# A change to a kernel

A Trainium2 kernel in raw Bass. Each change is traced through the code before it is run; then its result is given, and at the end why.

## The inputs

From the reference program:

~~~python
D_MODEL = 1024
BATCH = 1
SEQ = 1024
DEPTH = 2
DEC_BATCH = 8
DEC_SEQ = 4
PAST_LEN = 8192
PAGE_SIZE = 128
N_EVEN = (DEPTH + 1) // 2
N_ODD = DEPTH // 2
MLA_HEADS = 8
MLA_NOPE = 64
MLA_ROPE = 32
MLA_V = 64
MLA_Q_LORA = 384
MLA_KV_LORA = 256
MLA_WIDTH = MLA_HEADS * MLA_V
MLA_SCALE = (MLA_NOPE + MLA_ROPE) ** -0.5
ROPE_THETA = 10000.0
S5_GROUPS = 32
S5_GROUP_CH = 16
S5_STATE = 64
S5_WIDTH = S5_GROUPS * S5_GROUP_CH
NSA_HEADS = 16
NSA_KV_GROUPS = 2
NSA_REP = NSA_HEADS // NSA_KV_GROUPS
NSA_HEAD_DIM = 64
NSA_WIDTH = NSA_HEADS * NSA_HEAD_DIM
NSA_KV_WIDTH = NSA_KV_GROUPS * NSA_HEAD_DIM
NSA_BLOCK = 64
NSA_TOPK = 16
NSA_WINDOW = 512
NSA_QCHUNK = 64
NSA_SCALE = NSA_HEAD_DIM ** -0.5
FORCED_BONUS = float(NSA_REP + 1)
Q_BLOCK = 128
EPS = 1e-6
EVEN_SIZES = (MLA_Q_LORA, MLA_KV_LORA, MLA_ROPE, MLA_WIDTH, S5_WIDTH, S5_WIDTH)
EVEN_IN = sum(EVEN_SIZES)
ODD_SIZES = (NSA_WIDTH,) + (NSA_KV_WIDTH,) * 6 + (3 * NSA_HEADS, NSA_WIDTH)
ODD_IN = sum(ODD_SIZES)
~~~

The reference program's inputs, by name, type and shape:

~~~text
x_prompt: float32 [1, 1024, 1024]
x_sample: float32 [8, 4, 1024]
cache_mla: float32 [1, 640, 128, 288]
state_s5: float32 [1, 8, 32, 64, 2]
cache_nsa_kv: float32 [1, 640, 128, 4, 2, 64]
state_nsa_win: float32 [1, 8, 512, 2, 2, 64]
page_table: int32 [8, 64]
norm_even: float32 [1, 1024]
w_in_even: float32 [1, 1024, 2208]
mla_g_q: float32 [1, 384]
mla_g_kv: float32 [1, 256]
mla_w_uq: float32 [1, 384, 8, 96]
mla_w_uk: float32 [1, 256, 8, 64]
mla_w_uv: float32 [1, 256, 8, 64]
s5_lambda_re: float32 [1, 32, 64]
s5_lambda_im: float32 [1, 32, 64]
s5_log_dt: float32 [1, 32]
s5_b_re: float32 [1, 32, 64, 16]
s5_b_im: float32 [1, 32, 64, 16]
s5_c_re: float32 [1, 32, 16, 64]
s5_c_im: float32 [1, 32, 16, 64]
s5_d: float32 [1, 32, 16]
s5_w_glu: float32 [1, 512, 512]
s5_b_glu: float32 [1, 512]
w_out_even: float32 [1, 1024, 1024]
norm_odd: float32 [1, 1024]
w_in_odd: float32 [1, 1024, 2864]
nsa_pe_k: float32 [1, 64, 64]
nsa_pe_v: float32 [1, 64, 64]
nsa_phi1_k: float32 [1, 4096, 64]
nsa_phi2_k: float32 [1, 64, 64]
nsa_phi1_v: float32 [1, 4096, 64]
nsa_phi2_v: float32 [1, 64, 64]
w_out_odd: float32 [1, 1024, 1024]
norm_final: float32 [1024]
~~~

## The kernel

This version passes the check below. Parts that the changes do not touch are left out, as marked.

~~~python
from contextlib import ExitStack
import numpy as np
import concourse.bass as bass
import concourse.mybir as mybir
F32 = mybir.dt.float32
I32 = mybir.dt.int32
ALU = mybir.AluOpType
ACT = mybir.ActivationFunctionType
AX = mybir.AxisListType.X
ds = bass.ds
P = 128
D_MODEL, SEQ, DB, DT = 1024, 1024, 8, 4
NS = DB * DT
NTOK = SEQ + NS
NTILE = SEQ // P
# ... lines 16 to 92 left out
        S = {n: cleared(nc, ctx, "ev_s_" + n) for n in names}
# ... lines 94 to 162 left out
                    link = Chain(dve, S["dv"])
                    dve.wait_ge(S["ss"], 1)
                    nc.vector.tensor_scalar(st[:n, 1:2], st[:n, 0:1], 1.0 / D_MODEL, EPS, ALU.mult, ALU.add).then_inc(S["ms"], 1)
                    dve.wait_ge(S["sd"], 1)
                    nc.vector.reciprocal(st[:n, 3:4], st[:n, 2:3]).then_inc(S["rs"], 1)
                    dve.wait_ge(S["rs"], 1)
                    nc.vector.tensor_scalar(h[:n], x[:n], st[:n, 3:4], None, ALU.mult).then_inc(S["rs"], 1)
                    dve.wait_ge(S["T"], 1)
                    for b in range(2):
                        nc.vector.tensor_tensor(hT[:, 4 * b:4 * b + 4, :n], bank[:, b, :4 * n].rearrange("p (k t) -> p k t", k=4),
                                                g[:, 4 * b:4 * b + 4].unsqueeze(2).broadcast_to((P, 4, n)), ALU.mult).then_inc(S["hT"], 1)
                    dve.wait_ge(S["tok"], 1)
                    nc.vector.tensor_copy(low[:n, 0:512], bank[:n, 2, :]).then_inc(S["low"], 1)
                    nc.vector.tensor_copy(low[:n, 512:LOW], bank[:n, 3, 0:LOW - 512]).then_inc(S["low"], 1)
                    dve.wait_ge(S["ss2"], 2)
                    link(nc.vector.tensor_scalar(st[:n, 6:7], st[:n, 4:5], 1.0 / QL, EPS, ALU.mult, ALU.add))
                    nc.vector.tensor_scalar(st[:n, 7:8], st[:n, 5:6], 1.0 / KVL, EPS, ALU.mult, ALU.add).then_inc(S["ms"], 1)
                    dve.wait_ge(S["low"], 2)
                    hr = ROPE // 2
                    x1, x2 = low[:n, QL + KVL:QL + KVL + hr], low[:n, QL + KVL + hr:LOW]
                    nc.vector.tensor_tensor(rt[:n, 0], x1, trig[:n, 0], ALU.mult)
                    nc.vector.tensor_tensor(rt[:n, 1], x2, trig[:n, 1], ALU.mult)
                    nc.vector.tensor_tensor(rt[:n, 2], x1, trig[:n, 1], ALU.mult)
                    link(nc.vector.tensor_tensor(rt[:n, 3], x2, trig[:n, 0], ALU.mult))
                    nc.vector.tensor_tensor(rows[:n, KVL:KVL + hr], rt[:n, 0], rt[:n, 1], ALU.subtract)
                    link(nc.vector.tensor_tensor(rows[:n, KVL + hr:ROW], rt[:n, 2], rt[:n, 3], ALU.add))
                    dve.wait_ge(S["sd"], 2)
                    link(nc.vector.reciprocal(st[:n, 6:8], st[:n, 4:6]))
                    nc.vector.tensor_scalar(cqn[:n], low[:n, 0:QL], st[:n, 6:7], None, ALU.mult).then_inc(S["cqn"], 1)
                    nc.vector.scalar_tensor_tensor(out=rows[:n, 0:KVL], in0=low[:n, QL:QL + KVL], scalar=st[:n, 7:8],
                                                   in1=gkv[:n], op0=ALU.mult, op1=ALU.mult).then_inc(S["rows"], 1)
                    dve.wait_ge(S["fm"], 2)
                    for e in range(4):
                        src = bank[:, 5, e * n:(e + 1) * n]
                        if prompt:
                            nc.vector.tensor_copy(uS[:, e, :].rearrange("p (j k) -> p j k", j=CH), src.rearrange("p (k j) -> p j k", j=CH)).then_inc(S["u"], 1)
                        else:
                            nc.vector.tensor_copy(uS[:, e, :n].rearrange("p (t b) -> p t b", t=DT), src.rearrange("p (b t) -> p t b", t=DT)).then_inc(S["u"], 1)
                    dve.wait_ge(S["T2"], 1)
                    nc.vector.tensor_tensor(cqT[:, :, ds(tok0, n)], bank[:, 7, :3 * n].rearrange("p (k t) -> p k t", k=3),
                                            gq[:].unsqueeze(2).broadcast_to((P, 3, n)), ALU.mult)
                    nc.vector.tensor_copy(ckvT[:, :, ds(tok0, n)], bank[:, 0, :2 * n].rearrange("p (k t) -> p k t", k=2))
                    link(nc.vector.tensor_copy(krT[NOPE:QD, ds(tok0, n)], bank[NOPE:QD, 0, 2 * n:3 * n]))
        with nc.Fori(0, NTILE) as i:
            tile(P, i * P, True, i)
            next_iteration(nc, S.values())
        tile(NS, SEQ, False, None)
def attention(nc, c, block, S, buf, units, qT, kdim):
    bank = c["bank"]
    p, pT, nmax, den, rden = (buf[k] for k in ("p", "pT", "nmax", "den", "rden"))
    n = len(units)
    side = buf.get("side", {})
    def width(u):
        return units[u]["nblk"] * P
    def scores_ps(u):
        return bank[:, 2 * (u % 2):2 * (u % 2) + 2, :].rearrange("p a b -> p (a b)")
    pT_ps = bank[:, 4:6, :].rearrange("p a b -> p (a b)")
    def o_ps(u):
        return bank[:, 6, (u % 2) * HD:(u % 2 + 1) * HD]
    @block.tensor
    def _(pe):
        def scores(u):
            unit = units[u]
            if buf["qk_ready"]:
                pe.wait_ge(S["qk"], buf["qk_ready"])
            if u >= 2:
                pe.wait_ge(S["exp"], u - 1)
            w = width(u)
            for lo in range(0, w, 512):
                hi = min(w, lo + 512)
                t = nc.tensor.matmul(scores_ps(u)[:, lo:hi], qT[:kdim, unit["q0"]:unit["q0"] + P], unit["kT"][:, lo:hi], start=True, stop=True)
            t.then_inc(S["sc"], 1)
        def values(u):
            unit = units[u]
            pe.wait_ge(S["exp"], u + 1)
            if u >= 1:
                pe.wait_ge(S["pT"], u)
            for b in range(unit["nblk"]):
                t = nc.tensor.transpose(pT_ps[:, b * P:(b + 1) * P], p[:, u % 2, b * P:(b + 1) * P], c["ident"][:])
            t.then_inc(S["tr"], 1)
# ... lines 243 to 250 stand in the diff
            t.then_inc(S["pv"], 1)
        buf["pe_before"](pe)
        scores(0)
        for u in range(n):
            if ("pe", u) in side:
                side["pe", u](pe)
            if u + 1 < n:
                scores(u + 1)
            values(u)
            if u >= 1:
                weighted(u - 1)
        weighted(n - 1)
    @block.scalar
    def _(act):
        for u in range(n):
            act.wait_ge(S["mx"], u + 1)
            if u >= 2:
                act.wait_ge(S["tr"], u - 1)
                act.wait_ge(S["rd"], u - 1)
            nc.scalar.activation(p[:, u % 2, :width(u)], scores_ps(u)[:, :width(u)], ACT.Exp, bias=nmax[:, u % 2:u % 2 + 1],
                                 accum_out=den[:, u % 2:u % 2 + 1]).then_inc(S["exp"], 1)
            if ("act", u) in side:
                side["act", u](act)
    @block.vector
    def _(dve):
        link = Chain(dve, S["dv"])
        def maximum(u):
            dve.wait_ge(S["sc"], u + 1)
            for lo, m in units[u]["masks"]:
                link(nc.vector.tensor_tensor(scores_ps(u)[:, lo:lo + P], scores_ps(u)[:, lo:lo + P], m, ALU.add))
# ... lines 281 to 286 stand in the diff
                dve.wait_ge(S["pv"], u - 1)
            nc.vector.tensor_copy(pT[:, u % 2, :width(u)], pT_ps[:, :width(u)]).then_inc(S["pT"], 1)
        def out(u):
            dve.wait_ge(S["pv"], u + 1)
            dve.wait_ge(S["rd"], u + 1)
            units[u]["finish"](o_ps(u), rden[:, u % 2:u % 2 + 1], link).then_inc(S["o"], 1)
        buf["dve_before"](dve, link)
        maximum(0)
        for u in range(n):
            if ("dve", u) in side:
# ... lines 297 to 305 stand in the diff
def mla_prompt(nc, a, d, c, act_t):
    cqT, ckvT, krT, oa, qlat, qrope = (act_t[k] for k in ("cqT", "ckvT", "krT", "oa", "qlat", "qrope"))
    bank = c["bank"]
    with ExitStack() as ctx:
        ctx.callback(nc.all_engine_barrier)
        def sb(name, shape):
            return ctx.enter_context(nc.sbuf_tensor(name, shape, F32))
        cosT = sb("mp_cos", [P, NTOK])
        sinT = sb("mp_sin", [P, NTOK])
        rt = sb("mp_rt", [P, 2, 512])
        wq = sb("mp_wq", [P, 3, QD + ROPE])
        wk = sb("mp_wk", [P, 2, NOPE])
        wkT = sb("mp_wkT", [NOPE, 2, P])
        wv = sb("mp_wv", [P, 2, MV])
        qT = sb("mp_qT", [P, NTOK])
        v = sb("mp_v", [P, NTILE, MV])
        buf = {"p": sb("mp_p", [P, 2, SEQ]), "pT": sb("mp_pT", [P, 2, SEQ]), "nmax": sb("mp_nmax", [P, 2]),
               "den": sb("mp_den", [P, 2]), "rden": sb("mp_rden", [P, 2])}
        S = {n: cleared(nc, ctx, "mp_s_" + n) for n in ["tab", "w", "pre", "ev"] + ATT_SEMS}
        half = ROPE // 2
        with nc.Block() as block:
            @block.sync
            def _(sp):
                sp.dma_start(cosT[NOPE:QD], a["c_rope_cosT"]).then_inc(S["tab"], 16)
                sp.dma_start(sinT[NOPE:QD], a["c_rope_sinT"]).then_inc(S["tab"], 16)
                sp.wait_ge(S["tab"], 32)
        with nc.Fori(0, MH) as h:
            with nc.Block() as block:
                @block.sync
                def _(sp):
                    uq = a["mla_w_uq"][0].rearrange("(k p) h e -> p k h e", p=P)
                    sp.dma_start(wq[:, :, 0:QD], uq[:, :, ds(h, 1), :].rearrange("p k h e -> p k (h e)")).then_inc(S["w"], 16)
                    for lo, src in ((QD, NOPE + half), (QD + half, NOPE)):
                        sp.dma_start(wq[:, :, lo:lo + half], uq[:, :, ds(h, 1), src:src + half].rearrange("p k h e -> p k (h e)")).then_inc(S["w"], 16)
                    for dst, src in ((wk, a["mla_w_uk"]), (wv, a["mla_w_uv"])):
                        sp.dma_start(dst[:], src[0].rearrange("(k p) h e -> p k h e", p=P)[:, :, ds(h, 1), :].rearrange("p k h e -> p k (h e)")).then_inc(S["w"], 16)
                parts = ((0, 512), (512, 512), (SEQ, NS))
                def pe_before(pe):
                    pe.wait_ge(S["w"], 80)
                    for j, (t0, n) in enumerate(parts):
                        for k in range(3):
                            nc.tensor.matmul(bank[:QD, 2 * j, :n], wq[:, k, 0:QD], cqT[:, k, t0:t0 + n], start=k == 0, stop=k == 2)
                        for k in range(3):
                            t = nc.tensor.matmul(bank[NOPE:QD, 2 * j + 1, :n], wq[:, k, QD:QD + ROPE], cqT[:, k, t0:t0 + n], start=k == 0, stop=k == 2)
                        t.then_inc(S["pre"], 1)
                    for i in range(NTILE):
                        for k in range(2):
                            t = nc.tensor.matmul(bank[:, 6, i * MV:(i + 1) * MV], ckvT[:, k, i * P:(i + 1) * P], wv[:, k, :], start=k == 0, stop=k == 1)
                    for k in range(2):
                        t = nc.tensor.transpose(bank[:NOPE, 7, k * P:(k + 1) * P], wk[:, k, :], c["ident"][:])
                    t.then_inc(S["pre"], 1)
                    pe.wait_ge(S["ev"], 2)
                    for j in range(2):
                        for k in range(2):
                            t = nc.tensor.matmul(bank[:NOPE, 2 * j, :], wk[:, k, :], ckvT[:, k, j * 512:(j + 1) * 512], start=k == 0, stop=k == 1)
                        t.then_inc(S["pre"], 1)
                    pe.wait_ge(S["ev"], 5)
                    for k in range(2):
                        t = nc.tensor.matmul(bank[:, 4, k * NS:(k + 1) * NS], wkT[:, k, :], qT[:NOPE, SEQ:NTOK], start=True, stop=True)
                    t.then_inc(S["pre"], 1)
                def dve_before(dve, link):
                    for j, (t0, n) in enumerate(parts):
                        dve.wait_ge(S["pre"], j + 1)
                        nc.vector.tensor_scalar(qT[:NOPE, t0:t0 + n], bank[:NOPE, 2 * j, :n], MLA_SCALE, None, ALU.mult)
                        nc.vector.scalar_tensor_tensor(out=rt[NOPE:QD, 0, :n], in0=bank[NOPE:QD, 2 * j, :n], scalar=MLA_SCALE,
                                                       in1=cosT[NOPE:QD, t0:t0 + n], op0=ALU.mult, op1=ALU.mult)
                        link(nc.vector.scalar_tensor_tensor(out=rt[NOPE:QD, 1, :n], in0=bank[NOPE:QD, 2 * j + 1, :n], scalar=MLA_SCALE,
                                                            in1=sinT[NOPE:QD, t0:t0 + n], op0=ALU.mult, op1=ALU.mult))
                        nc.vector.tensor_tensor(qT[NOPE:QD, t0:t0 + n], rt[NOPE:QD, 0, :n], rt[NOPE:QD, 1, :n], ALU.add).then_inc(S["ev"], 1)
                        dve.wait_ge(S["ev"], j + 1)
                    dve.wait_ge(S["pre"], 4)
                    nc.vector.tensor_copy(v[:].rearrange("p i e -> p (i e)"), bank[:, 6, :]).then_inc(S["ev"], 1)
                    nc.vector.tensor_copy(wkT[:].rearrange("p k e -> p (k e)"), bank[:NOPE, 7, 0:2 * P]).then_inc(S["ev"], 1)
                    for j in range(2):
                        dve.wait_ge(S["pre"], 5 + j)
                        nc.vector.tensor_copy(krT[:NOPE, j * 512:(j + 1) * 512], bank[:NOPE, 2 * j, :]).then_inc(S["qk"], 1)
                    dve.wait_ge(S["pre"], 7)
                    link(nc.vector.tensor_copy(qlat[:, :, ds(h, 1), :].rearrange("p k h t -> p k (h t)"), bank[:, 4, 0:2 * NS].rearrange("p (k t) -> p k t", k=2)))
                    nc.vector.tensor_copy(qrope[NOPE:QD, ds(h, 1), :].rearrange("p h t -> p (h t)"), qT[NOPE:QD, SEQ:NTOK]).then_inc(S["qk"], 1)
                def finish(i):
# ... lines 386 to 424 left out
        S = {n: cleared(nc, ctx, "ms_s_" + n) for n in names}
# ... lines 426 to 787 left out
        S = {n: cleared(nc, ctx, "sp_s_" + n) for n in names}
# ... lines 789 to 890 left out
        S = {n: cleared(nc, ctx, "ss_s_" + n) for n in names}
# ... lines 892 to 971 left out
        S = {n: cleared(nc, ctx, "eo_s_" + n) for n in names}
# ... lines 973 to 1076 left out
        S = {n: cleared(nc, ctx, "op_s_" + n) for n in names}
# ... lines 1078 to 1204 left out
        S = {n: cleared(nc, ctx, "cm_s_" + n) for n in names}
# ... lines 1206 to 1330 left out
def nsa_prompt(nc, a, d, c, o):
    kv, ksT, kwT, gate, kcp, vcp, oall = (o[k] for k in ("kv", "ksT", "kwT", "gate", "kcp", "vcp", "oall"))
    bank = c["bank"]
    NC = 2 * NTILE
    with ExitStack() as ctx:
        ctx.callback(nc.all_engine_barrier)
        def sb(name, shape):
            return ctx.enter_context(nc.sbuf_tensor(name, shape, F32))
        qT = sb("np_q", [P, SEQ])
        gh = sb("np_gh", [P, 3, NTILE])
        cmask = sb("np_cmask", [P, NTILE, NC])
        sc = sb("np_sc", [P, NTILE, NC])
        cm = sb("np_cm", [P, 3, NTILE])
        pcT = sb("np_pcT", [P, SEQ])
        coef = sb("np_coef", [P, 2])
        buf = {"p": sb("np_p", [P, 2, SEQ]), "pT": sb("np_pT", [P, 2, SEQ]), "nmax": sb("np_nmax", [P, 2]),
               "den": sb("np_den", [P, 2]), "rden": sb("np_rden", [P, 2])}
        s_tab = cleared(nc, ctx, "np_s_tab")
        s_zero = cleared(nc, ctx, "np_s_zero")
        S = {n: cleared(nc, ctx, "np_s_" + n) for n in ["q", "cs", "cx", "ce", "cp", "ct", "ctt", "cv"] + ATT_SEMS}
        with nc.Block() as block:
            @block.sync
            def _(sp):
                sp.dma_start(cmask[:], a["c_cmask"]).then_inc(s_tab, 16)
                sp.wait_ge(s_zero, 2)
                for gg in range(NG):
                    sp.dma_start(kcp[HD:HD + 1, gg, :], a["c_cpos"]).then_inc(s_tab, 16)
                sp.wait_ge(s_tab, 48)
            @block.vector
            def _(dve):
                nc.vector.memset(qT[HD:HQ], 0.0).then_inc(s_zero, 1)
                nc.vector.memset(kcp[HD:HQ], 0.0).then_inc(s_zero, 1)
                nc.vector.memset(pcT[:], 0.0).then_inc(s_zero, 1)
                dve.wait_ge(s_zero, 3)
        for gg in range(NG):
            with nc.Fori(gg * NR, (gg + 1) * NR) as h:
                with nc.Block() as block:
                    @block.sync
                    def _(sp):
                        sp.dma_start(qT[:HD, :], d["qT"][ds(h * HD, HD), 0:SEQ]).then_inc(S["q"], 16)
                        sp.dma_start(qT[HD:HD + 1, :], a["c_slope"][ds(h, 1), :]).then_inc(S["q"], 16)
                    def pe_before(pe):
                        pe.wait_ge(S["q"], 32)
                        for i in range(NTILE):
                            t = nc.tensor.matmul(bank[:, 7, i * NC:(i + 1) * NC], qT[:HQ, i * P:(i + 1) * P], kcp[:HQ, gg, :], start=True, stop=True)
                        t.then_inc(S["cs"], 1)
                    def dve_before(dve, link):
                        link(nc.vector.tensor_copy(gh[:], gate[:, 0:NTILE, :].rearrange("p i (b h) -> p b i h", b=3)[:, :, :, ds(h, 1)].rearrange("p b i h -> p b (i h)")))
                    def cmp_max(dve, link):
                        V = nc.vector
                        dve.wait_ge(S["cs"], 1)
                        link(V.tensor_tensor(sc[:], bank[:, 7, 0:NTILE * NC].rearrange("p (i n) -> p i n", i=NTILE), cmask[:], ALU.add))
                        link(V.tensor_reduce(cm[:, 0], sc[:], AX, ALU.max))
                        link(V.tensor_scalar(cm[:, 0], cm[:, 0], -1e20, None, ALU.max))
                        V.tensor_tensor(sc[:], sc[:], cm[:, 0].unsqueeze(2).broadcast_to((P, NTILE, NC)), ALU.subtract).then_inc(S["cx"], 1)
                    def cmp_exp(act):
                        act.wait_ge(S["cx"], 1)
                        nc.scalar.activation(sc[:], sc[:], ACT.Exp).then_inc(S["ce"], 1)
                    def cmp_norm(dve, link):
                        V = nc.vector
                        dve.wait_ge(S["ce"], 1)
                        link(V.tensor_reduce(cm[:, 1], sc[:], AX, ALU.add))
                        link(V.tensor_scalar(cm[:, 1], cm[:, 1], 1e-30, None, ALU.max))
                        link(V.reciprocal(cm[:, 2], cm[:, 1]))
                        link(V.tensor_tensor(cm[:, 2], cm[:, 2], gh[:, 0], ALU.mult))
                        V.tensor_tensor(sc[:], sc[:], cm[:, 2].unsqueeze(2).broadcast_to((P, NTILE, NC)), ALU.mult).then_inc(S["cp"], 1)
                    def cmp_turn(half):
                        def f(pe):
                            pe.wait_ge(S["cp"], 1)
                            if half:
                                pe.wait_ge(S["ctt"], 1)
                            for i in range(4):
                                t = nc.tensor.transpose(bank[:NC, 7, i * P:(i + 1) * P], sc[:, 4 * half + i, :], c["ident"][:])
                            t.then_inc(S["ct"], 1)
                        return f
                    def cmp_turned(half):
                        def f(dve, link):
                            dve.wait_ge(S["ct"], half + 1)
                            nc.vector.tensor_copy(pcT[:NC, half * 512:(half + 1) * 512], bank[:NC, 7, :]).then_inc(S["ctt"], 1)
                        return f
                    def cmp_values(pe):
                        pe.wait_ge(S["ctt"], 2)
                        for i in range(NTILE):
                            for lo in range(0, P, HD):
                                t = nc.tensor.matmul(bank[lo:lo + HD, 7, i * HD:(i + 1) * HD], pcT[:, i * P + lo:i * P + lo + HD], vcp[:, gg * HD:(gg + 1) * HD], start=True, stop=True)
                        t.then_inc(S["cv"], 1)
                    def cmp_add(dve, link):
                        dve.wait_ge(S["cv"], 1)
                        dve.wait_ge(S["o"], NTILE)
# ... lines 1420 to 1426 stand in the diff
                            dst = oall[:, i, ds(h * HD, HD)]
                            if branch == 1:
                                return nc.vector.tensor_scalar(dst, o_ps, coef[:, 0:1], None, ALU.mult)
                            return nc.vector.scalar_tensor_tensor(out=dst, in0=o_ps, scalar=coef[:, 0:1], in1=dst, op0=ALU.mult, op1=ALU.add)
                        return f
                    units = []
                    for i in range(NTILE):
                        units.append({"q0": i * P, "nblk": i + 1, "kT": ksT[:HQ, gg, :], "masks": [(i * P, c["causal"][:])], "finish": finish(i, 1),
                                      "v": lambda b: kv[:, b, 3 * KVW + gg * HD:3 * KVW + (gg + 1) * HD]})
                    for i in range(NTILE):
                        b0 = max(0, i - WIN // P)
                        masks = [((i - b0) * P, c["causal"][:])] + ([(0, c["winlow"][:])] if i >= WIN // P else [])
                        units.append({"q0": i * P, "nblk": i - b0 + 1, "kT": kwT[:HQ, gg, b0 * P:], "masks": masks, "finish": finish(i, 2),
                                      "v": lambda b, b0=b0: kv[:, b0 + b, 5 * KVW + gg * HD:5 * KVW + (gg + 1) * HD]})
                    buf.update(pe_before=pe_before, dve_before=dve_before, qk_ready=0, side=side)
                    attention(nc, c, block, S, buf, units, qT, HQ)
                next_iteration(nc, S.values())
def nsa_sample(nc, a, d, c, o):
    kTs, kcT, vc = (o[k] for k in ("kTs", "kcT", "vc"))
    bank = c["bank"]
    NQ = NH * DT
    GP = 4
    NG4 = NPAGE // GP
    SEL = NBLK + 1
    with ExitStack() as ctx:
        ctx.callback(nc.all_engine_barrier)
        def sb(name, shape):
            return ctx.enter_context(nc.sbuf_tensor(name, shape, F32))
        qall = sb("ns_qall", [P, NR, NS])
        q = sb("ns_q", [P, NQ])
        pg = sb("ns_pg", [P, NPAGE, 2 * KVW])
        kT = sb("ns_kT", [P, 2, 512])
        s = sb("ns_s", [NQ, PAST])
        sn = sb("ns_sn", [NQ, 2, DT])
        pT = sb("ns_pT", [P, 2, 512])
        pnT = sb("ns_pnT", [DT, 2, NQ])
        vnew = sb("ns_vnew", [DT, 2, KVW])
        calibi = sb("ns_calibi", [NQ, NBLK])
        bonus = sb("ns_bonus", [NQ, SEL])
        balibi = sb("ns_balibi", [NQ, SEL])
        kalibi = sb("ns_kalibi", [NQ, BLK])
        nalibi = sb("ns_nalibi", [NQ, DT])
        walibi = sb("ns_walibi", [NQ, WIN])
        same = sb("ns_same", [NQ, NQ])
        pc = sb("ns_pc", [NQ, NBLK])
        pcT = sb("ns_pcT", [NPAGE, 2, NQ])
        vcb = sb("ns_vcb", [NPAGE, 2, KVW])
        score = sb("ns_score", [NQ, SEL])
        left = sb("ns_left", [NQ, 2, SEL])
        top = sb("ns_top", [NQ, 2, 8])
        selb = sb("ns_selb", [NQ, SEL])
        st = sb("ns_st", [NQ, 8])
        gmax = sb("ns_gmax", [NQ, NG4 + 1])
        gden = sb("ns_gden", [NQ, NG4 + 1])
        win = sb("ns_win", [P, WIN // P, 2 * KVW])
        sw = sb("ns_sw", [NQ, WIN])
        wden = sb("ns_wden", [NQ, 2])
        wmax = sb("ns_wmax", [NQ, 3])
        wT = sb("ns_wT", [P, WIN // P * NQ])
        kwin = sb("ns_kwin", [P, WIN])
        ob = sb("ns_ob", [NQ, 3, HD])
        s_w = cleared(nc, ctx, "ns_s_w")
        s_zero = cleared(nc, ctx, "ns_s_zero")
        names = ["q", "new", "cs", "cx", "ce", "pc", "pcT", "imp", "sel", "co", "tr", "kT", "sc", "s", "mx", "exp", "pt", "pT", "pv", "ob", "st", "dv",
                 "wt", "wk", "ws", "wx", "we", "wp", "wpT", "wo", "nk", "ep"]
        S = {n: cleared(nc, ctx, "ns_s_" + n) for n in names}
        s_group = [cleared(nc, ctx, f"ns_s_group{i}") for i in range(NG4)]
        def load_group(eng, b, gi):
            pages = [eng.value_load(c["pages"][0:1, ds(b * NPAGE + GP * gi + j, 1)], min_val=0, max_val=POOL - 1) for j in range(GP)]
            for j, page in enumerate(pages):
                eng.dma_start(pg[:, GP * gi + j, :], a["cache_nsa_kv"][0, ds(page, 1)].rearrange("a p k g d -> (a p) (k g d)")[:, 2 * KVW:4 * KVW]).then_inc(s_group[gi], 16)
        def load_rest(eng, b):
            for gi in range(NG4 // 2, NG4):
                load_group(eng, b, gi)
        def load_next(eng, b, queue):
            nxt = eng.snap((b + 1) % DB)
            for gi in range(queue, NG4 // 2, 2):
                eng.wait_ge(S["pv"], gi + 1)
                eng.sem_clear(s_group[gi])
                load_group(eng, nxt, gi)
# ... lines 1507 to 1705 left out
    gate, oall = o["gate"], o["oall"]
# ... lines 1707 to 1723 left out
        S = {n: cleared(nc, ctx, "oo_s_" + n) for n in names}
# ... lines 1725 to 1842 left out
                o["oall"] = odd.enter_context(nc.sbuf_tensor("oall", [P, NTILE, NW], F32, side="right"))
# ... lines 1844 to 1907 left out
~~~

## The check

Each version is built for the chip and then run in the instruction-level simulator with its race detector on. The run must end, and the outputs must be finite and agree with the reference within bounds. A version can fail by a data race, a semaphore race, a deadlock, NaN or inf, wrong values, a read of memory that it has not written, or a refusal by the build. The simulator fills memory that was never written with NaN and refuses most reads of bytes that still belong to an earlier tile. The race detector takes semaphore waits and drains, with what follows from them, as order. Queue order serves between TensorE's matmuls and transposes, except in the row-tile case below; on another engine it does not order a compute instruction's write after an earlier compute instruction's read, whatever the distance. It also counts as data races, when nothing orders them, two engines on one PSUM bank and 32-partition quadrant, reads included; two matmuls from different row tiles of one tiling mode into one bank and quadrant; and two Pool instructions in which different Q7 cores both read or both write the same 16 partitions, the cores being counted from each operand's start partition. A wait on an engine's compute instruction covers its earlier compute instructions. Most reads of SBUF or PSUM bytes last written under another tensor's name are refused, padding included.

## Change 1, to the kernel above

~~~diff
--- before.py
+++ after.py
@@ -243,8 +243,8 @@
         def weighted(u):
             unit = units[u]
             pe.wait_ge(S["pT"], u + 1)
-            if u >= 2:
-                pe.wait_ge(S["o"], u - 1)
+            if u >= 1:
+                pe.wait_ge(S["o"], u)
             for lo in range(0, P, HD):
                 for b in range(unit["nblk"]):
                     t = nc.tensor.matmul(o_ps(u)[lo:lo + HD], pT[:, u % 2, b * P + lo:b * P + lo + HD], unit["v"](b), start=b == 0, stop=b == unit["nblk"] - 1)
@@ -281,6 +281,8 @@
             nc.vector.tensor_reduce(nmax[:, u % 2:u % 2 + 1], scores_ps(u)[:, :width(u)], AX, ALU.max, negate=True).then_inc(S["mx"], 1)
         def turned(u):
             dve.wait_ge(S["exp"], u + 1)
+            if u >= 2:
+                dve.wait_ge(S["o"], u - 1)
             nc.vector.reciprocal(rden[:, u % 2:u % 2 + 1], den[:, u % 2:u % 2 + 1]).then_inc(S["rd"], 1)
             dve.wait_ge(S["tr"], u + 1)
             if u >= 2:
@@ -297,9 +299,9 @@
                 side["dve", u](dve, link)
             if u + 1 < n:
                 maximum(u + 1)
+            turned(u)
             if u >= 1:
                 out(u - 1)
-            turned(u)
         out(n - 1)
         dve.wait_ge(S["o"], n)
 ATT_SEMS = ["qk", "sc", "mx", "exp", "tr", "rd", "pT", "pv", "o", "dv"]
@@ -1420,7 +1422,7 @@
                         dst = oall[:, :, ds(h * HD, HD)]
                         link(nc.vector.tensor_tensor(dst, bank[:, 7, :].rearrange("p (i x) -> p i x", i=NTILE), dst, ALU.add))
                     side = {("dve", 0): cmp_max, ("act", 0): cmp_exp, ("dve", 1): cmp_norm, ("pe", 2): cmp_turn(0), ("dve", 3): cmp_turned(0),
-                            ("pe", 4): cmp_turn(1), ("dve", 5): cmp_turned(1), ("pe", 6): cmp_values, ("dve", NTILE + 1): cmp_add}
+                            ("pe", 4): cmp_turn(1), ("dve", 5): cmp_turned(1), ("pe", 6): cmp_values, ("dve", NTILE + 2): cmp_add}
                     def finish(i, branch):
                         def f(o_ps, r, link):
                             link(nc.vector.tensor_tensor(coef[:, 0:1], r, gh[:, branch, i:i + 1], ALU.mult))
~~~

### Trace

1. Hunks in order.
 - `weighted(u)`: its wait changes from `o` >= u-1 (u >= 2) to `o` >= u (u >= 1). It guards PSUM bank 6.
 - `turned(u)`: it gains `dve.wait_ge(S["o"], u - 1)` for u >= 2, before the write of `rden[:, u % 2]`.
 - DVE loop: `turned(u)` now precedes `out(u - 1)`.
 - `side`: `cmp_add` moves from ("dve", 9) to ("dve", 10), since NTILE is 8. It touches bank 7, `oall` and semaphores `cv`, `o` and `dv`.

2. Does the new order deadlock?
 - PE trip u runs scores(u+1), values(u), weighted(u-1). DVE trip u runs maximum(u+1), turned(u), out(u-1).
 - u=0: values(0) needs `exp` 1, and turned(0) needs `tr` 1.
 - u=1: values(1) needs `pT` 1. weighted(0) needs `pT` 1 and no `o`. turned(1) needs `tr` 2. out(0) needs `pv` 1.
 - u=2: weighted(1) needs `pT` 2 and `o` 1, which out(0) of the previous DVE trip gives. turned(2) needs `o` 1, `tr` 3 and `pv` 1, all supplied. out(1) needs `pv` 2.
 - Middle, u=9: weighted(8) needs `pT` 9 and `o` 8, given by turned(8) and out(7) in DVE trip 8.
 - Tail, n=16: weighted(15) needs `pT` 16 and `o` 15. out(14) supplies the latter after `pv` 15, then out(15) needs `pv` 16.
 Every wait points to an earlier position, so no cycle forms.

3. Can weighted(u) write bank 6 while out(u-1) reads it? Both column halves lie in one bank, and the Trainium skill's PSUM page says that two engines in one bank and quadrant collide even at disjoint columns. Formerly `pT` u+1 covered out(u-1), because turned(u) followed it. That cover is gone, and `pe.wait_ge(S["o"], u)` replaces it exactly: weighted(1) waits for out(0), weighted(15) for out(14). In the other direction, out(u) waits for `pv` u+1, while weighted(u+1) needs `o` u+1.

4. Which other buffers lose an order?
 - `rden`: turned(2) overwrites slot 0, which out(0) reads. The added `o` >= 1 covers that read; at u=15, `o` >= 14 covers out(13).
 - `coef`: out(u) rewrites the column that out(u-1) read. out(u) waits for `pv` u+1, from weighted(u), which had waited for `o` u. Ordered transitively.
 - `pT`: turned(u) still waits for `pv` u-1 before its copy.
 - `den`: exp(u) still waits for `rd` u-1, so reciprocal(u-2) has read its slot.

5. What is outstanding when `cmp_add` runs at its new place? The side call opens the trip. Before old trip 9, DVE had issued out(0) to out(7), so `dve.wait_ge(S["o"], NTILE)`, value 8, covered every one. Before new trip 10, trip 9 has also ended in out(8), whose increment takes `o` to 9.

6. Which bytes does out(8) touch? Unit 8 is the first of the second list: i=0, branch 2. Its `finish` links only the `coef` product, then returns `scalar_tensor_tensor(out=dst, ..., in1=dst)` with `dst = oall[:, 0, ds(h * HD, HD)]`, which increments `o` to 9. `cmp_add` reads and writes `oall[:, :, ds(h * HD, HD)]`, which includes i=0 of the same head. The regions overlap.

7. Does another wait cover out(8)? `cmp_add` waits for `cv` >= 1, signalled by the PE side at trip 6, before weighted(8) exists. Its other wait, `o` >= 8, is met by out(7). The link inside out(8) finished before the final instruction was issued. The link on `cmp_add`'s own add comes after that add. maximum(11), whose waits might help, follows the side call. Nothing lies between the writer and this read-modify-write except those two waits.

8. Might queue order on DVE suffice? The Trainium skill's VectorE page states that the drain does not make a same-engine read after write safe without a semaphore, and shows stale tails. The two instructions are adjacent here, with no covering wait or drain between them, so the `oall` read after out(8)'s write is unordered, and so are the two writes.

9. Is this instead a semaphore race? All `o` increments come in sequence from DVE, and the threshold 8 is always met by out(7). The threshold is simply one unit too low for the new place. The operands keep their shapes and memories, so no build refusal arises.

10. Ranking: the `attention` reorder is closed for bank 6, `rden` and `coef`. The moved `cmp_add` meets out(8)'s unfinished write to `oall[:, 0]` on every head and every schedule. The forecast is a data race report on `oall`, ahead of any value difference.

Verdict before the run: it fails with a data race (chance of passing: 4 in 100).

### Result

The version failed with a data race.

~~~text
RaceCondition: Single-core race (core 0)
READ(oall) without proper synchronization with prior op WRITE(oall) which is DVE instruction #1856, but this READ is only synchronized with DVE instructions through #1855.
Prior Instruction I-10194 : DVE TensorScalarPtr wait:S[np_s_dv]>=28 out=[dt.float32@oall_set:R[DVE_tmp_10026][[8192, 128], [1, 64]]] in=[dt.float32@bank_set+3072:[[4096, 128], [1, 64]], dt.float32@np_coef_set:[[2, 128], [1, 1]], dt.float32@oall_set:R[DVE_tmp_10026][[8192, 128], [1, 64]]] op0=AluOpType.mult reverse0=False op1=AluOpType.add reverse1=False apply_transpose=False is_tensor_scalar_addr=False is_scalar_tensor_tensor=True is_tensor_tensor_scan=False negate_second_output=False  update:S[np_s_o]++1
Current Instruction I-10197 : DVE TensorTensor wait:S[np_s_o]>=8 out=[dt.float32@oall_set:R[DVE_tmp_10026][[8192, 128], [1024, 8], [1, 64]]] in=[dt.float32@bank_set+3584:[[4096, 128], [1, 512]], dt.float32@oall_set:R[DVE_tmp_10026][[8192, 128], [1024, 8], [1, 64]]] op=AluOpType.add  update:S[np_s_dv]++1
~~~

## Trying a fix

Steps 5 to 7 found this: `I-10194` is out(8)'s `scalar_tensor_tensor` into `oall`, instruction #1856, and `I-10197` is `cmp_add`'s add, which waits for `np_s_o>=8` and is synchronized only through #1855. The moved call needs the ninth `o` increment, so the threshold becomes `NTILE + 1`.

~~~diff
--- before.py
+++ after.py
@@ -1419,5 +1419,5 @@
                     def cmp_add(dve, link):
                         dve.wait_ge(S["cv"], 1)
-                        dve.wait_ge(S["o"], NTILE)
+                        dve.wait_ge(S["o"], NTILE + 1)
                         dst = oall[:, :, ds(h * HD, HD)]
                         link(nc.vector.tensor_tensor(dst, bank[:, 7, :].rearrange("p (i x) -> p i x", i=NTILE), dst, ALU.add))
~~~

Before trip 10 opens, out(0) to out(8) have been issued, so `o` reaches 9 without help from later DVE work and the wait cannot deadlock. It orders out(8)'s `oall` write before the add's read and write, and `cmp_add`'s own link orders out(9) after it. No space is added. The remaining risk is a second race in the reordered `attention`, hidden behind this first report; its waits on `o`, `pv` and `rd` appear closed. Chance of passing: 93 in 100.

The patched version passed the check.

The run confirms the raised wait and the reordered `attention` together in the simulator; the patched version was not run on a chip. The patch cures the fault. All four hunks of the change stay, and only the overlap of the add with out(8)'s write, which shares its bytes, is given up. Returning `cmp_add` to `("dve", NTILE + 1)` with the old wait is another place to mend, at the cost of the move; no run tested it.

## Why change 1 failed

The deciding rule is the checker's: order between VectorE instructions comes from waits and drains, and the Trainium skill's VectorE page supports it with stale tail columns measured on trn2. Before the change, `cmp_add` opened trip 9 with out(7) the last issued, so value 8 sufficed. A chip could likewise add onto old `oall` values and lose part of the i=0 window term (this pair not run on a chip).

The trace in hindsight. The forecast was right. Steps 5 to 7 decided it, and step 8 rightly refused queue order as a guard.

Step 7's "The link inside out(8) finished" and the try's statement that the link of `cmp_add` orders out(9) after it rest on `Chain`, whose body is left out; the wait on `np_s_dv` that the writer shows and the increment of it that the add shows fit them.

The patched version passes with only this threshold changed. That bears out steps 2 to 4 for the simulator: the new order in `attention` does not deadlock, and bank 6, `rden` and `coef` are ordered.

To carry over. When a call that waits on a running count moves to a later trip of a software-pipelined loop, recount which increments precede the new place. If a newly preceding instruction touches the same bytes and at least one of the two writes them, the threshold must include its increment, or another wait or a drain must order the two, even on the same VectorE queue; between TensorE's matmuls and transposes queue order serves, except in the row-tile case.
